# A change to a kernel

A Trainium2 kernel in raw Bass. Each change is traced through the code before it is run; then its result is given, and at the end why.

## The inputs

From the reference program:

~~~python
D_MODEL = 1024
BATCH = 1
SEQ = 256
DEPTH = 4
CHUNK = 64
QBLOCK = 128
ROPE_THETA = 10000.0
EPS = 1e-6
N_MIXERS = 3
N_A = (DEPTH + 2) // 3
N_B = (DEPTH + 1) // 3
N_C = DEPTH // 3
A_WIDTH = D_MODEL
CONV_WIDTH = 3
B_HEADS = 16
B_HEAD_DIM = 64
B_WIDTH = B_HEADS * B_HEAD_DIM
IDX_HEADS = 8
IDX_DIM = 64
IDX_ROPE_DIM = 32
TOPK_MAX = 256
B_IN_COLS = 4 * B_WIDTH + IDX_HEADS * IDX_DIM + IDX_DIM + IDX_HEADS
C_HEADS = 16
C_Q_LORA = 384
C_KV_LORA = 256
C_NOPE = 64
C_ROPE = 32
C_V = 64
C_QK = C_NOPE + C_ROPE
C_WIDTH = C_HEADS * C_V
C_IN_COLS = C_Q_LORA + C_KV_LORA + C_ROPE + C_WIDTH
DEPTH_2 = 2
N_MIXERS_2 = 2
EXPAND = 2
D_INNER = EXPAND * D_MODEL
POOL_WINDOWS = (2, 4, 8, 16)
N_POOL_GROUPS = len(POOL_WINDOWS)
POOL_GROUP_DIM = D_INNER // N_POOL_GROUPS
SB_HEADS = 16
SB_QK_DIM = 64
SB_V_DIM = D_INNER // SB_HEADS
SB_QK_WIDTH = SB_HEADS * SB_QK_DIM
Q_BLOCK = 128
RMS_EPS = 1e-6
N_POOL_LAYERS = (DEPTH_2 + 1) // 2
N_SB_LAYERS = DEPTH_2 // 2
def setup_inputs(seed=0):
    out = dict(first_inputs(seed))
    for name, value in second_inputs(seed + 1).items():
        if name != "x":
            out[name + "_2"] = value
    return out
def setup_inputs(seed=0):
    import zlib
    import numpy as np
    out = dict(_drawn_inputs(seed))
    spreads = {}
    factors = {'b_norm': 2.781,
     'b_q_norm': 8.0,
     'b_k_norm': 8.0,
     'c_norm': 8.0,
     'c_q_lat_norm': 8.0,
     'c_kv_lat_norm': 8.0,
     'c_q_norm': 8.0,
     'c_k_norm': 8.0,
     'norm_g_2': 4.042,
     'pool_scale_2': 7.192,
     'norm_f_2': 2.712}
    for name, (base, spread) in spreads.items():
        noise = np.random.default_rng([zlib.crc32(name.encode()), seed]).standard_normal(out[name].shape)
        drawn = base * np.exp(spread * noise) if base else spread * noise
        out[name] = __import__('jax').numpy.asarray(drawn.astype(out[name].dtype))
    for name, factor in factors.items():
        out[name] = (out[name] * factor).astype(out[name].dtype)
    return out
~~~

## The kernel

This version passes the check below. Parts that the changes do not touch are left out, as marked.

~~~python
from contextlib import ExitStack
import numpy as np
import concourse.bass as bass
from concourse import mybir
F32 = mybir.dt.float32
F32R = mybir.dt.float32r
I32 = mybir.dt.int32
ACT = mybir.ActivationFunctionType
ALU = mybir.AluOpType
ds = bass.ds
P = 128
D = 1024
T = 256
NK = D // P
NT = T // P
SLOT = 4096
# ... lines 17 to 21 left out
HEADS = 16
# ... lines 23 to 26 left out
A0, B0, C0, A1, P0, S0, END = 0, 10, 22, 36, 46, 62, 78
G_A, G_CW, G_CB, G_B, G_C, G_N2, G_NF = 0, 16, 64, 80, 88, 96, 112
G_QL, G_KVL, G_BQ, G_BK, G_CQ, G_CK, G_PS = 120, 123, 125, 126, 127, 128, 129
G_COLS = 145
C_ID, C_ONE, C_TRI, C_RB, C_RI, C_SEL1, C_SEL2, C_INV = 0, 128, 256, 384, 512, 640, 671, 701
C_COLS = 703
def shape_constants():
    c = np.zeros((P, C_COLS), np.float32)
# ... lines 35 to 37 left out
    for col, block, half, used in ((C_RB, 64, 32, 64), (C_RI, 64, 16, 32)):
        for b in range(0, P, block):
            for i in range(half):
                c[b + i + half, col + b + i] = -1.0
                c[b + i, col + b + i + half] = 1.0
# ... lines 43 to 56 left out
    head_sel = np.repeat(np.eye(HEADS), 64, 1).astype(np.float32)
    return c, chunk, stick, count.reshape(1, 4 * T), head_sel
class Chain:
    def __init__(self, eng, sem):
        self.eng, self.sem, self.n, self.reg, self.per = eng, sem, 0, None, 0
# ... lines 62 to 67 left out
    def enter(self, reg, first, per):
        self.reg, self.per, self.n, self.start = reg, per, self.n - first * per, self.n
    def leave(self, trips):
        self.reg, self.n = None, self.start + trips * self.per
def build(nc, a, out):
    ctx = ExitStack()
    with ctx:
        base = [16512]
        def at(name, shape, dt, offset):
            return nc.alloc_sbuf_tensor_at(name, shape, dt, offset=offset)
        def put(name, shape, dt=F32):
# ... lines 79 to 81 left out
            return at(name, shape, dt, offset)
        raw = [put(f"raw{i}", [P, SLOT]) for i in range(2)]
        whi = [put(f"whi{i}", [P, SLOT], F32R) for i in range(2)]
        wlo = [put(f"wlo{i}", [P, SLOT], F32R) for i in range(2)]
# ... lines 86 to 90 left out
        sqx = at("sqx", [P, 2 * NK, T], F32, xh_at)
        sqy = at("sqy", [P, 2 * NK, T], F32, yh_at)
        arena_at = base[0]
        arena = put("arena", [P, 48, T])
        tile_bytes = 4 * T
        y2h = at("y2h", [P, NK, T], F32R, arena_at)
        y2l = at("y2l", [P, NK, T], F32R, arena_at + 8 * tile_bytes)
        ySh = at("ySh", [P, NK, T], F32R, arena_at + 32 * tile_bytes)
        ySl = [at(f"ySl{i}", [P, 4, T], F32R, arena_at + 8 * i * tile_bytes) for i in range(2)]
# ... lines 100 to 105 stand in the diff
        vB = at("vB", [P, NT, 1024], F32, arena_at + 16 * tile_bytes)
        vC = at("vC", [P, NT, 1024], F32, arena_at + 32 * tile_bytes)
        vS = at("vS", [P, NT, 2048], F32, arena_at + 16 * tile_bytes)
        score = at("score", [P, W384], F32, arena_at + 37 * tile_bytes)
        relu = [at(f"relu{i}", [P, W384], F32, arena_at + 37 * tile_bytes + 4 * W384 * (i + 1)) for i in range(2)]
        head_sel = at("head_sel", [HEADS, 64 * HEADS], F32, arena_at + 42 * tile_bytes)
        head_selr = at("head_selr", [HEADS, 64 * HEADS], F32R, arena_at + 42 * tile_bytes)
        yrow = at("yrow", [P, NT, D], F32, arena_at + 16 * tile_bytes)
        count = at("count", [P, 4 * T], F32, arena_at + 43 * tile_bytes)
        cst = put("cst", [P, C_COLS])
        ident, ones, tri = (cst[:, c:c + P] for c in (C_ID, C_ONE, C_TRI))
        rotB, rotI = cst[:, C_RB:C_RB + P], cst[:, C_RI:C_RI + P]
# ... lines 118 to 124 left out
        wi = put("wi", [P, NT, 8])
# ... lines 126 to 129 left out
        sin_part = [at(f"sin_part{i}", [P, 2, T], F32, work_at + 8 * T * i) for i in range(2)]
        fh = at("fh", [HEADS, T], F32R, work_at + 16 * W384)
        fl = at("fl", [HEADS, T], F32R, work_at + 20 * W384)
        fac = put("fac", [P, 6, NT * HEADS])
# ... lines 134 to 138 left out
        acc = ctx.enter_context(nc.psum_tensor("acc", [P, 4, 512], F32))
        aux = ctx.enter_context(nc.psum_tensor("aux", [P, 4, 512], F32))
        sems = {}
        def sem(name):
            if name not in sems:
                sems[name] = ctx.enter_context(nc.semaphore(name))
            return sems[name]
        landed = [sem("landed0"), sem("landed1")]
        hi_ready, lo_ready = sem("hi_ready"), sem("lo_ready")
        unit_done = sem("unit_done")
        block = ctx.enter_context(nc.Block())
        def acc_tile(s, n):
            return acc[:, 2 * s + n // 2, (n % 2) * T:(n % 2) * T + T]
# ... lines 152 to 166 left out
        for first in (A0 + 8, B0 + 10, C0 + 12, A1 + 8):
            shapes[first] = shapes[first + 1] = (4, 1024)
        for first in (P0 + 12, S0 + 12):
            for u in range(first, first + 4):
# ... lines 171 to 173 left out
        def half_cut(u):
            k, c = unit_shape(u)
            return (k + 1) // 2 * c, k * c
        FILLERS = (("v", 1), ("z", 1), ("z", 2), ("v", 2), ("z", 3), ("v", 3))
        FILL = [(f, 4 * half, 4) for f in range(6) for half in range(2)]
        FILLED = (2, 4, 6, 8, 10, 12)
        def free_slot(eng, u):
            eng.wait_ge(lo_ready, 2 * u - 2)
        @block.sync
        def _(sp):
            def load(u, pieces):
                if u >= 2:
                    free_slot(sp, u)
                for dst, src in pieces:
                    sp.dma_start(dst, src).then_inc(landed[u % 2], 16)
            def slot(u, k, c):
                return raw[u % 2][:, 0:k * c].rearrange("p (k c) -> p k c", k=k)
            def rows(w, k0, k, c0, c):
                return w.rearrange("(k p) c -> p k c", p=P)[:, k0:k0 + k, c0:c0 + c]
            def plain(u, w, k0, c0):
                k, c = unit_shape(u)
                if k % 4 == 0:
                    cuts = [(i * k // 4, k // 4, 0, c) for i in range(4)]
                else:
                    cuts = [(0, k, i * c // 4, c // 4) for i in range(4)]
                load(u, [(slot(u, k, c)[:, ka:ka + kn, ca:ca + cn], rows(w, k0 + ka, kn, c0 + ca, cn))
# ... lines 200 to 205 stand in the diff
                        sp.wait_ge(lo_ready, guard)
                    for s in range(4):
# ... lines 208 to 249 stand in the diff
            u, dst = B0 + 1, slot(B0 + 1, 8, 136)
            load(u, [(dst[:, :, 0:64], rows(w, 0, 8, 4608, 64)), (dst[:, :, 64:128], rows(w, 0, 8, 4608, 64)),
                     (dst[:, 0:4, 128:136], rows(w, 0, 4, 4672, 8)), (dst[:, 4:8, 128:136], rows(w, 4, 4, 4672, 8))])
            for n in range(8):
                plain(B0 + 2 + n, w, 0, 512 * n)
# ... lines 255 to 279 left out
            for t in range(NT):
                sp.wait_ge(sem("row_ready"), t + 1)
                sp.wait_ge(sem("row_ready_v"), t + 1)
                sp.dma_start(out[0, t * P:(t + 1) * P, :], yrow[:, t, :]).then_inc(sem("stored"), 16)
            sp.wait_ge(sem("stored"), 16 * NT)
        @block.scalar
# ... lines 286 to 296 stand in the diff
                if q % 2:
                    ins.then_inc(hi_ready, 1)
# ... lines 299 to 305 stand in the diff
                if 1 in part:
                    split_half(u % 2, cut, end)
            def renorm(m, gain):
                if gain is not None:
                    for n in range(NK):
# ... lines 311 to 322 stand in the diff
                        .then_inc(sem("sq_ready"), 1)
            def root(m):
                act.wait_ge(sem("ms_ready"), m + 1)
                A(rT[:, 2:4], rT[:, 0:2], ACT.Sqrt).then_inc(sem("sd_ready"), 1)
            def y_high(count, dst, src):
                act.wait_ge(sem("y_ready"), count)
                A(dst, src, ACT.Copy).then_inc(sem("yh_ready"), 1)
            y_count = [0]
            def conv_layer(u0, m):
                cgS, zr, sz, yA = (arena[:, n, :] for n in (10, 12, 14, 17))
# ... lines 333 to 343 stand in the diff
                ky = 0 if m == 0 else 8
                for b in range(2):
                    step(b, 0, b, u0 + b)
                with act.Fori(1, 4) as i:
                    for b in range(2):
                        step(b, i, i * 2 + b, i * 2 + (u0 + b))
                y_count[0] += 8
                split(u0 + 10)
            renorm(0, G_A)
            split(1)
            root(0)
            conv_layer(A0, 0)
            def sines(tables, done):
                act.wait_ge(sem("angle_ready"), done)
                for n in tables:
                    A(table[:, n, :], work[:, n, 0:T], ACT.Sin).then_inc(sem("table_ready"), 1)
            sines((2, 3), 2)
            renorm(1, G_B)
# ... lines 362 to 366 left out
            def take_heads(u, rows, squares, t, gain):
                act.wait_ge(unit_done, u + 1)
                src = acc[rows, 2 * (u % 2):2 * (u % 2) + 2, :].rearrange("p b (n t) -> p (b n) t", n=2)
                A(squares, src, ACT.Square)
                A(arena[rows, t:t + 4, :], src, ACT.Copy, scale=G[rows, gain:gain + 1]).then_inc(sem("qk_raw"), 1)
            def head_root(n, dst):
                act.wait_ge(sem("hms_ready"), n)
                A(dst, mean, ACT.Sqrt).then_inc(sem("hsd_ready"), 1)
            def factor_high(n, src):
                act.wait_ge(sem("f_psum"), n)
                A(fh[:, :], src, ACT.Copy).then_inc(sem("fh_ready"), 1)
            ALL, K4, Q4, K64 = slice(0, P), slice(64, 96), slice(0, 96), slice(0, 64)
            take_heads(B0 + 2, ALL, sqy[:, 0:4, :], 0, G_BQ)
            split(B0 + 4)
            for h in range(8):
# ... lines 382 to 384 left out
                A(relu[h % 2][:, :], aux[:, h % 2, 0:W384], ACT.Relu).then_inc(sem("idx_relu"), 1)
                if h == 1:
                    take_heads(B0 + 3, ALL, sqy[:, 4:8, :], 4, G_BQ)
            split(B0 + 5)
            take_heads(B0 + 4, ALL, sqy[:, 8:12, :], 8, G_BK)
            split(B0 + 6)
            take_heads(B0 + 5, ALL, sqy[:, 12:16, :], 12, G_BK)
            head_root(1, fq)
            split(B0 + 7)
            act.wait_ge(sem("sel_in"), 16)
            A(head_selr[:, :], head_sel[:, :], ACT.Copy).then_inc(sem("sel_ready"), 1)
            A(ident16[:, :], ident[0:HEADS, 0:HEADS], ACT.Copy).then_inc(sem("sel_ready"), 1)
            def values(v, u, n, s):
                act.wait_ge(unit_done, u + 1)
                for t in range(NT):
                    A(v[:, t, 512 * n:512 * n + 512], acc[:, 2 * s + t, :], ACT.Copy,
# ... lines 401 to 407 left out
            def silu(t, n, count):
                act.wait_ge(sem("z_raw"), count)
                A(arena[:, t:t + n, :], arena[:, t:t + n, :], ACT.Silu).then_inc(sem("z_ready"), 1)
# ... lines 411 to 413 left out
            def softmax_heads(layer, last_out):
# ... lines 415 to 417 left out
                for i in range(HEADS + 2):
                    if i < HEADS:
                        L, st = logit_buf(i)
                        act.wait_ge(sem("logits"), h0 + i + 1)
                        A(L[:, 0:P], L[:, 0:P], ACT.Exp, bias=st[:, 0:1], scale=nfq[:, i:i + 1], accum_out=st[:, 2:3])\
                            .then_inc(sem("exp_ready"), 1)
                        A(L[:, P:W384], L[:, P:W384], ACT.Exp, bias=st[:, 1:2], scale=nfq[:, HEADS + i:HEADS + i + 1],
                          accum_out=st[:, 3:4]).then_inc(sem("exp_ready"), 1)
                    if 2 <= i <= HEADS + 1:
# ... lines 427 to 430 left out
                        A(work[:, 2 + h % 2, :], aux[:, 2 + h % 2, 0:W384], ACT.Copy)\
# ... lines 432 to 438 left out
            def latents(u, n0, count):
# ... lines 440 to 445 left out
                A(arena[:, 8 + n0:8 + n0 + count, :], src[:, 0:count, :], ACT.Square).then_inc(sem("lat_sq"), 1)
# ... lines 447 to 452 left out
            A(arena[K4, 13, :], arena[K4, 38, :], ACT.Square).then_inc(sem("lat_sq"), 1)
            act.wait_ge(sem("lms_ready"), 1)
            A(cf[:, LFAC:LFAC + 4], cf[:, LMEAN:LMEAN + 4], ACT.Sqrt).then_inc(sem("lsd_ready"), 1)
# ... lines 456 to 460 left out
            for n in range(4):
# ... lines 462 to 469 left out
                A(sqx[K64, 4 * n:4 * n + 4, :], src, ACT.Square).then_inc(sem("k_sq"), 1)
                split(C0 + 6 + n)
            act.wait_ge(sem("ssq_heads"), 3)
            for n in range(4):
                take_heads(C0 + 8 + n, Q4, sqx[Q4, 4 * n:4 * n + 4, :], 4 * n, G_CQ)
# ... lines 475 to 483 left out
            renorm(3, G_A + 8)
# ... lines 485 to 487 left out
            renorm(4, G_N2)
            split(P0 + 1)
            root(4)
            for i, (kind, g) in enumerate(POOL_UNITS):
                if kind == "x":
                    split(P0 + i + 2)
                elif kind == "z":
                    split(P0 + i + 2)
                    act.wait_ge(sem("z_raw"), 4 + g + 1)
                    A(arena[:, 39:43, :], arena[:, 39:43, :], ACT.Silu).then_inc(sem("z_ready"), 1)
                else:
                    y_count[0] += 1
                    dst = (yh if g < 2 else y2h)[:, 4 * (g % 2):4 * (g % 2) + 4, :]
                    y_high(y_count[0], dst, arena[:, 39:43, :])
                    split(P0 + i + 2)
                if (kind, g) in (("z", 0), ("mix", 0), ("mix", 1), ("mix", 2)):
                    n = g + (kind == "mix")
                    act.wait_ge(sem("pooled"), n + 1)
                    A(ph[:, :, :], pad[2][:, :, 16:16 + T], ACT.Copy).then_inc(sem("ph_ready"), 1)
# ... lines 507 to 509 left out
            renorm(5, G_N2 + 8)
# ... lines 511 to 520 left out
            for i in range(HEADS + 1):
# ... lines 522 to 525 left out
                if i < HEADS:
                    z, l = work[:, i % 2, :], work[:, 2 + i % 2, :]
                    act.wait_ge(sem("zs_ready"), i + 1)
                    me.link(A(l, z, ACT.Abs))
                    me.link(A(l, l, ACT.Exp, scale=-1.0))
                    A(l, l, ACT.Ln, bias=1.0).then_inc(sem("ln_ready"), 1)
                if i < 14:
                    split_quarter(S0 + 7 + i // 2, i % 2 * 2)
                if 1 <= i <= HEADS:
# ... lines 535 to 538 left out
                    A(work[:, 4 + h % 2, :], work[:, h % 2, :], ACT.Exp).then_inc(sem("a_ready"), 1)
# ... lines 540 to 550 left out
            for t in range(NT):
                act.wait_ge(sem("out_psum"), 2 * t + 1)
                A(yrow[:, t, 0:512], acc[:, 2 * t, :], ACT.Copy, scale=rT[:, 4 + t:5 + t])\
                    .then_inc(sem("row_ready"), 1)
        @block.vector
        def _(dve):
# ... lines 557 to 565 stand in the diff
                c = half_cut(u)[1] // 4
                c = slice(c * q, c * q + c)
                ins = TT(wlo[u % 2][:, c], raw[u % 2][:, c], whi[u % 2][:, c].bitcast(F32), ALU.subtract)
                if q % 2:
                    ins.then_inc(lo_ready, 1)
            def split(u, part=(0, 1)):
                cut, end = half_cut(u)
                if 0 in part:
                    dve.wait_ge(hi_ready, 2 * u + 1)
                    split_half(u % 2, 0, cut)
                if 1 in part:
# ... lines 577 to 586 stand in the diff
                            dve.wait_ge(unit_done, (A0, B0, C0, A1, P0, S0, END)[m])
                        dst = xT[:, 2 * c:2 * c + 2, :]
                        src = aux[:, c, :].rearrange("p (n t) -> p n t", n=2)
                        if m == 0:
                            V.tensor_copy(dst, src).then_inc(sem("x_ready"), 1)
                        else:
                            TT(dst, src, dst, ALU.add).then_inc(sem("x_ready"), 1)
                    if c and gain is not None:
                        dve.wait_ge(sem("x_ready"), 4 * m + c)
                        for n in (2 * c - 2, 2 * c - 1):
                            dve.wait_ge(sem("xh_ready"), 8 * m + n + 1)
                            STT(xl[:, n, :], xT[:, n, :], G[:, gain + n:gain + n + 1], xh[:, n, :].bitcast(F32),
                                ALU.mult, ALU.subtract).then_inc(sem("xl_ready"), 1)
                    if c and m == 6:
                        dve.wait_ge(sem("x_ready"), 4 * m + c)
# ... lines 602 to 609 stand in the diff
                me.link(TT(arena[:, 0:2, :], arena[:, 0:2, :], arena[:, 2:4, :], ALU.add))
                TT(arena[:, 0, :], arena[:, 0, :], arena[:, 1, :], ALU.add).then_inc(sem("sq_sum"), 1)
            def newton(x, ms, t):
                me.link(TT(t, x, x, ALU.mult))
                me.link(STT(t, t, -0.5, ms, ALU.mult, ALU.mult))
# ... lines 615 to 631 left out
            def take(u, t, name, scale=None, s=None):
                dve.wait_ge(unit_done, u + 1)
                for c in range(2):
                    src, dst = two(acc[:, 2 * (u % 2 if s is None else s) + c, :]), arena[:, t + 2 * c:t + 2 * c + 2, :]
                    if scale is None:
                        ins = TT(dst, src, rb, ALU.mult)
                    else:
                        ins = STT(dst, src, scale, rb, ALU.mult, ALU.mult)
                ins.then_inc(sem(name), 1)
            dve.wait_ge(sem("ga_psum"), 1)
            me.link(V.tensor_copy(G[:, 0:16], acc[:, 3, 0:16]))
            renorm(0, G_A)
# ... lines 644 to 649 left out
            def conv_layer(u0, j2, k):
                cgS, u0t, zr, bgr, sz, c1, g, yA = (arena[:, n, :] for n in (10, 11, 12, 13, 14, 15, 16, 17))
                w0 = G_CW + 24 * j2
                def col(n, j):
                    return G[:, ds(j + n, 1)]
                def step(b, j, u):
                    dve.wait_ge(unit_done, u + 1)
                    TT(zr, acc_tile(b, 3), r[:, :], ALU.mult).then_inc(sem("zr_ready"), 1)
                    dve.wait_ge(sem("cg_ready"), j + (8 * k + 1))
# ... lines 659 to 671 stand in the diff
                    step(b, b, u0 + b)
                with dve.Fori(1, 4) as i:
                    me.enter(i, 1, 6)
                    for b in range(2):
                        step(b, i * 2 + b, i * 2 + (u0 + b))
                me.leave(3)
            conv_layer(A0, 0, 0)
            split(A0 + 10)
            renorm(1, G_B)
# ... lines 681 to 691 left out
            V.tensor_copy(wi[:, :, :], aux[:, 1, T:T + 16].rearrange("p (t h) -> p t h", t=NT)).then_inc(sem("wi_ready"), 1)
            side, rot = [0], [0]
            def rope_sin(rows, sin, n):
# ... lines 695 to 697 left out
                src = two(aux[:, 2 + side[0] % 2, :])[rows, 0:n, :]
                by = sin[rows].rearrange("p (n t) -> p n t", n=1).broadcast_to([rows.stop - rows.start, n, T])
                TT(sin_part[rot[0] % 2][rows, 0:n, :], src, by, ALU.mult).then_inc(sem("side_used"), 1)
                side[0] += 1
                rot[0] += 1
            def spread_norm(rows, t, n_rope):
                dve.wait_ge(sem("side_psum"), side[0] + 1)
                dve.wait_ge(sem("rope_done"), n_rope)
                TT(arena[rows, t:t + 2, :], two(aux[:, 2 + side[0] % 2, :])[rows], arena[rows, t:t + 2, :], ALU.mult)\
                    .then_inc(sem("side_used"), 1)
                side[0] += 1
            def head_factor(n, dst, sums, coef, addend, post, const):
                dve.wait_ge(sem("ssq_heads"), n)
                for t in range(NT):
                    c = slice(HEADS * t, HEADS * t + HEADS)
                    ins = TS(mean[:, c], sums[:, c], coef[:, t:t + 1],
                             addend if isinstance(addend, float) else addend[:, t:t + 1], ALU.mult, ALU.add)
# ... lines 715 to 717 left out
                me.link(V.reciprocal(dst, dst))
                if post is None:
                    newton(dst, mean, scrap).then_inc(sem("hr_ready"), 1)
                    return
                me.link(newton(dst, mean, scrap))
                for t in range(NT):
                    c = slice(HEADS * t, HEADS * t + HEADS)
                    ins = TS(dst[:, c], dst[:, c], post[:, t:t + 1], const, ALU.mult, ALU.mult)
                if dst is fq:
# ... lines 727 to 729 left out
            def factor_low(n, src):
                dve.wait_ge(sem("fh_ready"), n)
                TT(fl[:, :], src, fh[:, :].bitcast(F32), ALU.subtract).then_inc(sem("fl_ready"), 1)
            ALL = slice(0, P)
# ... lines 734 to 738 left out
            for h in range(8):
                dve.wait_ge(sem("idx_relu"), h + 1)
                for t, (lo, hi) in enumerate(((0, P), (P, W384))):
                    w, src = wi[:, t, h:h + 1], relu[h % 2]
                    if h == 0:
                        dve.wait_ge(sem("wi_ready"), 1)
                        ins = TS(score[:, lo:hi], src[:, lo:hi], w, None, ALU.mult)
                    else:
                        ins = STT(score[:, lo:hi], src[:, lo:hi], w, score[:, lo:hi], ALU.mult, ALU.add)
# ... lines 748 to 758 left out
            def top64(lo, hi):
# ... lines 760 to 764 left out
                TS(pick[:, lo:hi], s, (HIDDEN + TAKEN) / 2, NEG, ALU.is_gt, ALU.mult).then_inc(sem("picked"), 1)
# ... lines 766 to 787 left out
            def gate(t, z0, bank, n):
# ... lines 789 to 791 left out
                TT(ytmp[:, :], acc[:, bank, 0:T], arena[:, z0 + t, :], ALU.mult).then_inc(sem("y_ready"), 1)
# ... lines 793 to 825 left out
            def latents_low(u, n0, count, done):
                dve.wait_ge(sem("lath_ready"), n0 + count)
                dve.wait_ge(sem("lat_sq"), done)
                for n in range(n0, n0 + count):
                    gain = G_QL + n if n < 3 else G_KVL + n - 3
                    STT(yl[:, n, :], acc_tile(u % 2, n - n0), G[:, gain:gain + 1], yh[:, n, :].bitcast(F32),
                        ALU.mult, ALU.subtract).then_inc(sem("latl_ready"), 1)
# ... lines 833 to 904 left out
            def pool_y_low(g):
                dve.wait_ge(sem("yh_ready"), 32 + g + 1)
                rows = slice(4 * (g % 2), 4 * (g % 2) + 4)
                hi, lo = (yh, yl) if g < 2 else (y2h, y2l)
# ... lines 909 to 941 left out
            renorm(5, G_N2 + 8)
# ... lines 943 to 955 left out
            for i in range(HEADS + 3):
# ... lines 957 to 972 left out
                if 1 <= i <= HEADS:
                    h = i - 1
                    dve.wait_ge(sem("c_psum"), h + 1)
                    TT(work[:, h % 2, :], work[:, h % 2, :], aux[:, 2 + h % 2, 0:W384], ALU.subtract)\
                        .then_inc(sem("expo_ready"), 1)
                if i >= 3:
# ... lines 979 to 982 left out
                    TT(ytmp[:, :], acc[:, h % 2, 0:T], arena[:, 32 + h, :], ALU.mult).then_inc(sem("y_ready"), 1)
# ... lines 984 to 991 left out
            for t in range(NT):
                dve.wait_ge(sem("out_psum"), 2 * t + 2)
                TS(yrow[:, t, 512:1024], acc[:, 2 * t + 1, :], rT[:, 4 + t:5 + t], None, ALU.mult)\
                    .then_inc(sem("row_ready_v"), 1)
        @block.gpsimd
        def _(pool):
            TT, TS = nc.gpsimd.tensor_tensor, nc.gpsimd.tensor_scalar
            me = Chain(pool, sem("pool_chain"))
            nc.gpsimd.memset(grow[:, :, :], 1.0).then_inc(sem("grow_clear"), 1)
            pool.dma_start(table[:, 3, :].bitcast(I32), a["positions"].broadcast_to([P, T]))\
                .then_inc(sem("pos_in"), 16)
            pool.dma_start(mask[:, :], a["chunk_mask"]).then_inc(sem("mask_in"), 16)
            pool.dma_start(head_sel[:, :], a["head_sel"]).then_inc(sem("sel_in"), 16)
            yl_n = [0]
            def y_low(dst, src, high):
                yl_n[0] += 1
                pool.wait_ge(sem("yh_ready"), yl_n[0])
                TT(dst, src, high.bitcast(F32), ALU.subtract).then_inc(sem("yl_ready"), 1)
            def conv_layer(k):
                cgS, u0t, zr, bgr, sz, c1, g, yA = (arena[:, n, :] for n in (10, 11, 12, 13, 14, 15, 16, 17))
                if k == 1:
# ... lines 1013 to 1017 left out
                with pool.Fori(0, 8) as j:
# ... lines 1019 to 1024 left out
                    TT(yl[:, ds(j, 1), :], yA, yh[:, ds(j, 1), :].bitcast(F32), ALU.subtract)\
# ... lines 1026 to 1028 left out
            pool.wait_ge(sem("cst_in"), 16)
            me.link(nc.gpsimd.tensor_copy(arena[:, 24, :], table[:, 3, :].bitcast(I32)))
            def angles(n):
                ang = arena[:, 25, :]
                me.link(TS(ang, arena[:, 24, :], cst[:, C_INV + n:C_INV + n + 1], None, ALU.mult))
                for s, quarter in ((0, 0.25), (1, 0.0)):
# ... lines 1035 to 1037 left out
                    me.link(TS(k_, k_, MAGIC, None, ALU.subtract))
# ... lines 1039 to 1044 left out
                        me.link(TS(w_, w_, float(np.pi / 2), None, ALU.add))
                    TS(w_, w_, -PI_SAFE, PI_SAFE, ALU.max, ALU.min).then_inc(sem("angle_ready"), 1)
            def token_squares(m):
                pool.wait_ge(sem("sq_ready"), 2 * m + 2)
                me.link(TT(arena[:, 0:4, :], arena[:, 0:4, :], arena[:, 4:8, :], ALU.add))
                me.link(TT(arena[:, 0:2, :], arena[:, 0:2, :], arena[:, 2:4, :], ALU.add))
                TT(arena[:, 0, :], arena[:, 0, :], arena[:, 1, :], ALU.add).then_inc(sem("sq_sum"), 1)
            angles(1)
            conv_layer(0)
            token_squares(1)
            angles(0)
            rope_n = [0]
            def rope(tiles, cos, rows, use):
                n = rope_n[0]
                by = cos[rows].rearrange("p (n t) -> p n t", n=1).broadcast_to(list(tiles.shape))
                pool.wait_ge(sem("side_psum"), use + 1)
                me.link(TT(tiles, tiles, by, ALU.mult))
                pool.wait_ge(sem("side_used"), use + 1)
                TT(tiles, tiles, sin_part[n % 2][rows, 0:tiles.shape[1], :], ALU.add).then_inc(sem("rope_done"), 1)
                rope_n[0] += 1
            ALL, K4, Q4 = slice(0, P), slice(64, 96), slice(0, 96)
# ... lines 1066 to 1071 left out
            def y_parts(hi, lo):
                pool.wait_ge(sem("y_ready"), yl_n[0] + 1)
                nc.gpsimd.tensor_copy(hi, ytmp[:, :]).then_inc(sem("yh_ready"), 1)
                y_low(lo, ytmp[:, :], hi)
# ... lines 1076 to 1093 left out
            mid = slice(16, 16 + T)
            pool.wait_ge(sem("pad_clear"), 1)
            for g in range(4):
                pool.wait_ge(sem("xb_taken"), 2 * g + 2)
                src = 0
                for n in range(ORDER[g] + 1):
                    w, lo = 2 ** n, 2 ** (n + 1) - 1
                    dst = 1 + n % 2
                    me.link(TT(pad[dst][:, :, lo:16 + T], pad[src][:, :, lo:16 + T],
                               pad[src][:, :, lo - w:16 + T - w], ALU.add))
                    src = dst
# ... lines 1105 to 1107 left out
                TT(pad[2][:, :, mid], pad[src][:, :, mid], pad[0][:, :, mid], ALU.subtract).then_inc(sem("pooled"), 1)
                pool.wait_ge(sem("ph_ready"), g + 1)
                TT(pl[:, :, :], pad[2][:, :, mid], ph[:, :, :].bitcast(F32), ALU.subtract).then_inc(sem("pl_ready"), 1)
# ... lines 1111 to 1114 left out
            for h in range(HEADS):
                hi, lo = (yh[:, h], yl[:, h]) if h < 8 else (ySh[:, h - 8], ySl[h // 4 - 2][:, h % 4])
                y_parts(hi, lo)
            pool.wait_ge(sem("stick_in"), 16)
        @block.tensor
        def _(pe):
# ... lines 1121 to 1126 left out
            def w_view(u, k, c):
                return (whi[u % 2][:, 0:k * c].rearrange("p (k c) -> p k c", k=k),
                        wlo[u % 2][:, 0:k * c].rearrange("p (k c) -> p k c", k=k))
            def unit(u, tiles, h, l, before=None, k0=0, first=True, part=None):
                K, C = unit_shape(u)
# ... lines 1132 to 1140 stand in the diff
                    for n, (o, c, m) in enumerate(tiles):
                        ins = three(o, wh[:, k, c:c + m], wl[:, k, c:c + m], h[:, k0 + k, :], l[:, k0 + k, :],
                                    first and k == 0 and n % 2 == 0)
                if ka + kn == K:
                    ins.then_inc(unit_done, 1)
            def in_tiles(s):
                return [(acc_tile(s, n), P * n, P) for n in range(4)]
            def x_wait(m):
                def before(k):
                    pe.wait_ge(sem("xl_ready"), 8 * m + k + 1)
                    if k == 6 and m == 0:
                        transpose_parameters()
                        pe.wait_ge(sem("cst_in"), 16)
                return before
            def square_sums(m):
                if m < 6:
                    pe.wait_ge(sem("sq_sum"), m + 1)
                for n in range(1 if m < 6 else NK):
                    if m == 6 and n % 4 == 0:
                        pe.wait_ge(sem("sq_ready"), 2 * m + 1 + n // 4)
                    for t in range(NT):
# ... lines 1162 to 1169 left out
            def spread(m):
                pe.wait_ge(sem("rt_ready"), m + 1)
                for t in range(NT):
                    ins = mm(aux[:, 1, t * P:t * P + P], rT[:, 4 + t:5 + t].broadcast_to([P, P]), ident, True)
                ins.then_inc(sem("r_psum"), 1)
            def out_unit(u, k0, h, l, wait, first):
                unit(u, [(aux_tile(n), P * n, P) for n in range(NK)], h, l, wait, k0=k0, first=first)
            def last_out_unit(u, k0, h, l, before):
                wh, wl = w_view(u, 4, 1024)
                pe.wait_ge(lo_ready, 2 * u + 2)
                before()
                for n in range(NK):
                    c = slice(P * n, P * n + P)
                    for k in range(4):
                        ins = three(aux_tile(n), wh[:, k, c], wl[:, k, c], h[:, k0 + k, :], l[:, k0 + k, :], False)
                    if n % 2 and n < NK - 1:
# ... lines 1186 to 1198 stand in the diff
                nc.tensor.transpose(aux[:, 2, 0:P], grow[:, 0, :], ident)
                nc.tensor.transpose(aux[:, 2, P:P + 18], grow[0:18, 1, :], ident[0:18, 0:18]).then_inc(sem("g_psum"), 1)
            def out_pair(u, y0):
                out_unit(u, 0, yh, yl, lambda kt: pe.wait_ge(sem("yl_ready"), y0 + kt + 1), True)
                last_out_unit(u + 1, 4, yh, yl, lambda: pe.wait_ge(sem("yl_ready"), y0 + 8))
            def conv_layer(u0, m, k, y0):
                unit(u0, in_tiles(0), xh, xl, x_wait(m))
                square_sums(m)
                unit(u0 + 1, in_tiles(1), xh, xl, spread_late(m))
                whv, wlv = zip(*(w_view(b, 8, 512) for b in range(2)))
                with pe.Fori(1, 4) as i:
                    for b in range(2):
                        pe.wait_ge(sem("acc_free"), i * 2 + (8 * k + b - 1))
                        for kt in range(8):
                            if kt in (0, 4):
                                pe.wait_ge(lo_ready, i * 4 + (2 * (u0 + b) + 1 + kt // 4))
# ... lines 1215 to 1219 left out
                out_pair(u0 + 8, y0)
            conv_layer(A0, 0, 0, 0)
# ... lines 1222 to 1225 left out
            for k in range(8):
                if k in (0, 4):
                    pe.wait_ge(lo_ready, 2 * u + 1 + k // 4)
# ... lines 1229 to 1239 left out
            def rotate(tiles, rot, rows, out_rows):
                o = side_bank()
                mm(o[0:out_rows, 0:T * tiles.shape[1]], rot[rows, 0:out_rows], tiles, True)\
                    .then_inc(sem("side_psum"), 1)
            def token_sums(dst, squares, rows, by, first):
                n_by = by.shape[1]
                return [(dst[:, HEADS * t + n_by * i:HEADS * t + n_by * i + n_by],
                         squares[rows, i, t * P:t * P + P], by, first and t == 0 and i == 0)
                        for t in range(NT) for i in range(squares.shape[1])]
# ... lines 1249 to 1252 left out
            def between(products, signal, first, each):
                def before(k):
                    for p in products[max(0, k - first) * each:max(0, k - first + 1) * each]:
                        ins = mm(*p)
                        if p is products[-1] and signal:
                            ins.then_inc(sem(signal), 1)
                return before
            def factors_by_head(n, src, o):
                pe.wait_ge(sem("hr_ready"), n)
                for t in range(NT):
                    ins = nc.tensor.transpose(o[:, t * P:t * P + P], src[:, HEADS * t:HEADS * t + HEADS], ident)
# ... lines 1264 to 1270 left out
            ALL, K4, Q4, K64 = slice(0, P), slice(64, 96), slice(0, 96), slice(0, 64)
            pair_ones = cst[:, C_SEL2 + 14:C_SEL2 + 16]
# ... lines 1273 to 1277 left out
            for t in range(NT):
                ins = nc.tensor.transpose(aux[:, 1, T + 8 * t:T + 8 * t + 8], ytmp[0:8, t * P:t * P + P],
                                          ident[0:8, 0:8])
# ... lines 1281 to 1286 left out
            for h in range(8):
# ... lines 1288 to 1290 left out
                t, rows = 32 + h // 2, slice(64 * (h % 2), 64 * (h % 2) + 64)
                o = aux[:, h % 2, :]
                mm(o[:, 0:P], arena[rows, t, 0:P], arena[rows, 36, 0:P], True)
                mm(o[:, P:W384], arena[rows, t, P:T], arena[rows, 36, :], True).then_inc(sem("idx_s"), 1)
# ... lines 1295 to 1306 left out
            def v_unit(u, s, k0=0, kn=8):
                wh, wl = w_view(u, 8, 512)
                for k in range(k0, k0 + kn):
                    if k in (0, 4):
                        pe.wait_ge(lo_ready, 2 * u + 1 + k // 4)
# ... lines 1312 to 1333 left out
            def softmax_heads(layer, q, k, v):
                h0 = HEADS * layer
                for i in range(HEADS + 3):
# ... lines 1337 to 1351 left out
                    if i >= 3:
                        h = i - 3
                        t, rows = h // 2, slice(64 * (h % 2), 64 * (h % 2) + 64)
# ... lines 1355 to 1392 left out
            def ukv(n):
                u = C0 + 4 + n
                wh, wl = w_view(u, 2, 512)
                for k in range(2):
                    pe.wait_ge(lo_ready, 2 * u + 1 + k)
# ... lines 1398 to 1480 left out
            for i in range(HEADS + 2):
# ... lines 1482 to 1487 left out
                if 1 <= i <= HEADS:
# ... lines 1489 to 1492 left out
                    o, sp = aux[:, 2 + h % 2, :], work[:, 2 + h % 2, :]
                    mm(o[:, 0:T], tri, sp[:, 0:T], True)
                    mm(o[:, P:T], ones, sp[:, T:W384], False)
                    mm(o[:, T:W384], tri, sp[:, T:W384], False).then_inc(sem("c_psum"), 1)
# ... lines 1497 to 1516 left out
            for h in range(3):
                hi, lo = (yh[:, 4 * h:4 * h + 4], yl[:, 4 * h:4 * h + 4]) if h < 2 else (ySh[:, 0:4], ySl[0])
# ... lines 1519 to 1551 left out
~~~

## The check

Each version is built for the chip and then run in the instruction-level simulator with its race detector on. The run must end, and the outputs must be finite and agree with the reference within bounds. A version can fail by a data race, a semaphore race, a deadlock, NaN or inf, wrong values, a read of memory that it has not written, or a refusal by the build. The simulator fills memory that was never written with NaN and refuses most reads of bytes that still belong to an earlier tile.

## Change 1, to the kernel above

~~~diff
--- before.py
+++ after.py
@@ -100,6 +100,7 @@
         pad = [at(f"pad{i}", [P, 4, T + 16], F32, arena_at + (16 + 5 * i) * tile_bytes) for i in range(3)]
         ph = at("ph", [P, 4, T], F32R, arena_at + 31 * tile_bytes)
         pl = at("pl", [P, 4, T], F32R, arena_at + 35 * tile_bytes)
+        raw_third = at("raw_third", [P, SLOT], F32, arena_at + 32 * tile_bytes)
         upad = at("upad", [P, T + 2], F32, arena_at + 18 * tile_bytes)
         xrow = at("xrow", [P, NT, D], F32, arena_at)
         grow = at("grow", [P, 2, P], F32, arena_at + 22 * tile_bytes)
@@ -200,6 +201,14 @@
                          for ka, kn, ca, cn in cuts])
             def conv_layer(u0, j):
                 src = a["a_w_in"][j].rearrange("(k p) (s c) -> s p k c", p=P, s=4)
+                quad = a["a_w_in"][j].rearrange("(k p) (s c) -> p k s c", p=P, s=4)
+                def first_tile(k):
+                    return sp.dma_start(raw[0][:, 512 * k:512 * k + 512].rearrange("p (s c) -> p s c", s=4),
+                                        quad[:, k, :, 0:P])
+                def whole(dst, f, signal):
+                    to = dst[:, :].rearrange("p (k c) -> p k c", k=8)
+                    for s in range(4):
+                        sp.dma_start(to[:, :, s * P:s * P + P], src[s][:, :, f * P:f * P + P]).then_inc(signal, 16)
                 def step(b, f, guard):
                     dst = slot(b, 8, 512)
                     if guard is not None:
@@ -208,42 +217,25 @@
                         sp.dma_start(dst[:, :, s * P:s * P + P], src[s][:, :, ds(f * P, P)])\
                             .then_inc(landed[b], 16)
                 if u0 == 0:
-                    dst = slot(0, 8, 512)
-                    for k, signal in ((0, sem("first_half")), (4, landed[0])):
-                        for s in range(4):
-                            sp.dma_start(dst[:, k:k + 4, s * P:s * P + P], src[s][:, k:k + 4, 0:P]).then_inc(signal, 16)
-                    small_inputs(False)
-                    step(1, 1, None)
+                    for k in range(8):
+                        first_tile(k).then_inc(sem(f"first_in{k // 2}"), 16)
+                    sp.dma_start(cst[:, P:C_COLS], a["constants"][:, P:C_COLS]).then_inc(sem("cst_in"), 16)
+                    whole(raw[1], 1, landed[1])
+                    whole(raw_third, 2, landed[0])
+                    step(1, 3, 4)
                 else:
                     for b in range(2):
                         step(b, b, 2 * (u0 + b) - 2)
-                with sp.Fori(1, 4) as i:
+                with sp.Fori(2 if u0 == 0 else 1, 4) as i:
                     for b in range(2):
                         step(b, i * 2 + b, i * 4 + 2 * (u0 + b) - 2)
                 for h in range(2):
                     plain(u0 + 8 + h, a["a_w_out"][j], 4 * h, 0)
-            def small_inputs(first):
-                rows = ((G_A, "a_norm", 16), (G_CW, "a_conv_w", 48), (G_CB, "a_conv_b", 16), (G_B, "b_norm", 8),
-                        (G_C, "c_norm", 8), (G_N2, "norm_g_2", 16), (G_NF, "norm_f_2", 8),
-                        (G_QL, "c_q_lat_norm", 3), (G_KVL, "c_kv_lat_norm", 2))
-                for col, name, c in rows[:1] if first else rows[1:]:
-                    sp.dma_start(grow[col:col + c, 0, :], a[name].rearrange("(n c) -> n c", c=P))\
-                        .then_inc(sem("a_norm_in" if first else "grow_in"), 16)
-                if first:
-                    return
-                others = [(grow[g:g + 1, 0, 64 * half:64 * half + 64], a[name])
-                          for half in range(2) for g, name in ((G_BQ, "b_q_norm"), (G_BK, "b_k_norm"))]
-                others += [(grow[G_CQ:G_CQ + 1, 0, 0:96], a["c_q_norm"]), (grow[0:1, 1, 0:96], a["c_k_norm"]),
-                           (grow[17:18, 1, 0:64], a["c_k_norm"][:, 0:64]),
-                           (grow[1:17, 1, :], a["pool_scale_2"].rearrange("(n c) -> n c", c=P))]
-                for dst, src in others:
-                    sp.dma_start(dst, src).then_inc(sem("grow_in"), 16)
             sp.dma_start(ident, a["constants"][:, C_ID:C_ID + P]).then_inc(sem("ident_in"), 16)
-            for t in range(NT):
-                sp.dma_start(xrow[:, t, :], a["x"][0, t * P:(t + 1) * P, :]).then_inc(sem("x_in"), 16)
-            sp.dma_start(cst[:, P:C_COLS], a["constants"][:, P:C_COLS]).then_inc(sem("cst_in"), 16)
-            sp.wait_ge(sem("grow_clear"), 1)
-            small_inputs(True)
+            for half in range(2):
+                c = slice(512 * half, 512 * half + 512)
+                for t in range(NT):
+                    sp.dma_start(xrow[:, t, c], a["x"][0, t * P:(t + 1) * P, c]).then_inc(sem(f"x_in{half}"), 16)
             conv_layer(A0, 0)
             w = a["b_w_in"][0]
             plain(B0, w, 0, 4096)
@@ -286,11 +278,30 @@
         def _(act):
             me = Chain(act, sem("act_chain"))
             A = nc.scalar.activation
-            def split_half(b, lo, hi):
-                A(whi[b][:, lo:hi], raw[b][:, lo:hi], ACT.Copy).then_inc(hi_ready, 1)
+            def small_inputs(first):
+                rows = ((G_A, "a_norm", 16), (G_CW, "a_conv_w", 48), (G_CB, "a_conv_b", 16), (G_B, "b_norm", 8),
+                        (G_C, "c_norm", 8), (G_N2, "norm_g_2", 16), (G_NF, "norm_f_2", 8),
+                        (G_QL, "c_q_lat_norm", 3), (G_KVL, "c_kv_lat_norm", 2))
+                for col, name, c in rows[:1] if first else rows[1:]:
+                    act.dma_start(grow[col:col + c, 0, :], a[name].rearrange("(n c) -> n c", c=P))\
+                        .then_inc(sem("a_norm_in" if first else "grow_in"), 16)
+                if first:
+                    return
+                others = [(grow[g:g + 1, 0, 64 * half:64 * half + 64], a[name])
+                          for half in range(2) for g, name in ((G_BQ, "b_q_norm"), (G_BK, "b_k_norm"))]
+                others += [(grow[G_CQ:G_CQ + 1, 0, 0:96], a["c_q_norm"]), (grow[0:1, 1, 0:96], a["c_k_norm"]),
+                           (grow[17:18, 1, 0:64], a["c_k_norm"][:, 0:64]),
+                           (grow[1:17, 1, :], a["pool_scale_2"].rearrange("(n c) -> n c", c=P))]
+                for dst, src in others:
+                    act.dma_start(dst, src).then_inc(sem("grow_in"), 16)
+            act.wait_ge(sem("grow_clear"), 1)
+            small_inputs(True)
+            small_inputs(False)
+            def split_half(b, lo, hi, third=False):
+                A(whi[b][:, lo:hi], (raw_third if third else raw[b])[:, lo:hi], ACT.Copy).then_inc(hi_ready, 1)
             def split_quarter(u, q):
                 if q == 0:
-                    act.wait_ge(landed[u % 2], 64 * (u // 2 + 1))
+                    act.wait_ge(landed[u % 2], 64 * (u // 2 + u % 2))
                     act.wait_ge(unit_done, u - 1)
                 c = half_cut(u)[1] // 4
                 ins = A(whi[u % 2][:, c * q:c * q + c], raw[u % 2][:, c * q:c * q + c], ACT.Copy)
@@ -299,7 +310,7 @@
             def split(u, part=(0, 1)):
                 cut, end = half_cut(u)
                 if 0 in part:
-                    act.wait_ge(landed[u % 2], 64 * (u // 2 + 1))
+                    act.wait_ge(landed[u % 2], 64 * (u // 2 + u % 2))
                     if u >= 2:
                         act.wait_ge(unit_done, u - 1)
                     split_half(u % 2, 0, cut)
@@ -311,12 +322,11 @@
                         act.wait_ge(sem("x_ready"), 4 * m + n // 2 + 1)
                         A(xh[:, n, :], xT[:, n, :], ACT.Copy, scale=G[:, gain + n:gain + n + 1])\
                             .then_inc(sem("xh_ready"), 1)
-                        if m == 0 and n == 3:
-                            act.wait_ge(sem("first_half"), 64)
-                            split_half(0, 0, half_cut(0)[0])
-                if m == 0:
-                    act.wait_ge(landed[0], 64)
-                    split_half(0, *half_cut(0))
+                        if m == 0 and n % 2:
+                            q = n // 2
+                            act.wait_ge(sem(f"first_in{q}"), 32)
+                            A(whi[0][:, 1024 * q:1024 * q + 1024], raw[0][:, 1024 * q:1024 * q + 1024], ACT.Copy)\
+                                .then_inc(sem("first_hi") if q % 2 == 0 else hi_ready, 1)
                 for n in range(2):
                     act.wait_ge(sem("x_ready"), 4 * m + 2 * n + 2)
                     A(arena[:, 4 * n:4 * n + 4, :], xT[:, 4 * n:4 * n + 4, :], ACT.Square)\
@@ -333,11 +343,12 @@
                 def step(b, i, j, u):
                     act.wait_ge(unit_done, u + 1)
                     A(cgS, acc_tile(b, 1), ACT.Copy).then_inc(sem("cg_ready"), 1)
-                    act.wait_ge(landed[b], i * 64 + 64 * (u0 // 2 + 2))
-                    split_half(b, 0, SLOT // 2)
+                    act.wait_ge(landed[b], i * 64 + 64 * (u0 // 2 + 1 + b))
+                    third = isinstance(u, int) and u == A0
+                    split_half(b, 0, SLOT // 2, third)
                     act.wait_ge(sem("zr_ready"), ky + j + 1)
                     A(sz, zr, ACT.Silu).then_inc(sem("sz_ready"), 1)
-                    split_half(b, SLOT // 2, SLOT)
+                    split_half(b, SLOT // 2, SLOT, third)
                     act.wait_ge(sem("y_ready"), y0 + j + 1)
                     A(yh[:, ds(j, 1), :], yA, ACT.Copy).then_inc(sem("yh_ready"), 1)
                 y0 = y_count[0]
@@ -557,9 +568,17 @@
             me = Chain(dve, sem("dve_chain"))
             V = nc.vector
             TT, TS, STT = V.tensor_tensor, V.tensor_scalar, V.scalar_tensor_tensor
-            def split_half(b, lo, hi):
-                TT(wlo[b][:, lo:hi], raw[b][:, lo:hi], whi[b][:, lo:hi].bitcast(F32), ALU.subtract)\
-                    .then_inc(lo_ready, 1)
+            def split_half(b, lo, hi, third=False):
+                TT(wlo[b][:, lo:hi], (raw_third if third else raw[b])[:, lo:hi], whi[b][:, lo:hi].bitcast(F32),
+                   ALU.subtract).then_inc(lo_ready, 1)
+            def first_quarter(q):
+                c = slice(1024 * q, 1024 * q + 1024)
+                if q % 2 == 0:
+                    dve.wait_ge(sem("first_hi"), q // 2 + 1)
+                else:
+                    dve.wait_ge(hi_ready, q // 2 + 1)
+                TT(wlo[0][:, c], raw[0][:, c], whi[0][:, c].bitcast(F32), ALU.subtract)\
+                    .then_inc(sem("first_lo") if q % 2 == 0 else lo_ready, 1)
             def split_quarter(u, q):
                 if q % 2 == 0:
                     dve.wait_ge(hi_ready, 2 * u + 1 + q // 2)
@@ -577,10 +596,10 @@
                     dve.wait_ge(hi_ready, 2 * u + 2)
                     split_half(u % 2, cut, end)
             def renorm(m, gain):
-                if m == 0:
-                    dve.wait_ge(sem("x_psum"), 1)
                 for c in range(5):
                     if c < 4:
+                        if m == 0:
+                            dve.wait_ge(sem("x_psum"), c + 1)
                         if m and c < 3:
                             dve.wait_ge(sem("out_bank"), 3 * (m - 1) + c + 1)
                         elif m:
@@ -602,8 +621,8 @@
                         for n in (2 * c - 2, 2 * c - 1):
                             TS(arena[:, 40 + n, :], xT[:, n, :], G[:, G_NF + n:G_NF + n + 1], None, ALU.mult)\
                                 .then_inc(sem("xg_ready"), 1)
-                    if m == 0 and c in (2, 4):
-                        split(0, (c // 4,))
+                    if m == 0 and c:
+                        first_quarter(c - 1)
             def token_squares(m):
                 dve.wait_ge(sem("sq_ready"), 2 * m + 2)
                 me.link(TT(arena[:, 0:4, :], arena[:, 0:4, :], arena[:, 4:8, :], ALU.add))
@@ -659,13 +678,14 @@
                     TT(u0t, cgS, acc_tile(b, 2), ALU.mult).then_inc(sem("u0_ready"), 1)
                     TT(bgr, acc_tile(b, 0), r[:, :], ALU.mult).then_inc(sem("acc_free"), 1)
                     dve.wait_ge(hi_ready, u * 2 + 5)
-                    split_half(b, 0, SLOT // 2)
+                    third = isinstance(u, int) and u == A0
+                    split_half(b, 0, SLOT // 2, third)
                     dve.wait_ge(sem("u_ready"), j + (8 * k + 1))
                     me.link(TS(c1, upad[:, 2:T + 2], col(w0 + 16, j), col(G_CB + 8 * j2, j), ALU.mult, ALU.add))
                     me.link(STT(c1, upad[:, 1:T + 1], col(w0 + 8, j), c1, ALU.mult, ALU.add))
                     me.link(STT(c1, upad[:, 0:T], col(w0, j), c1, ALU.mult, ALU.add))
                     dve.wait_ge(hi_ready, u * 2 + 6)
-                    split_half(b, SLOT // 2, SLOT)
+                    split_half(b, SLOT // 2, SLOT, third)
                     dve.wait_ge(sem("gate_ready"), j + (8 * k + 1))
                     TT(yA, c1, g, ALU.mult).then_inc(sem("y_ready"), 1)
                 for b in range(2):
@@ -1132,9 +1152,13 @@
                 wh, wl = w_view(u, K, C)
                 ka, kn = part or (0, K)
                 for k in range(ka, ka + kn):
-                    if k == 0:
+                    if u == 0 and k % 4 == 0:
+                        pe.wait_ge(sem("first_lo"), k // 4 + 1)
+                    if u == 0 and k % 4 == 2:
+                        pe.wait_ge(lo_ready, k // 4 + 1)
+                    if u and k == 0:
                         pe.wait_ge(lo_ready, 2 * u + 1)
-                    if k == (K + 1) // 2:
+                    if u and k == (K + 1) // 2:
                         pe.wait_ge(lo_ready, 2 * u + 2)
                     if before:
                         before(k)
@@ -1186,13 +1210,17 @@
                         ins.then_inc(sem("out_bank"), 1)
                 ins.then_inc(unit_done, 1)
             pe.wait_ge(sem("ident_in"), 16)
-            pe.wait_ge(sem("x_in"), 32)
             for n in range(NK):
+                if n % 4 == 0:
+                    pe.wait_ge(sem(f"x_in{n // 4}"), 32)
                 for t in range(NT):
                     ins = nc.tensor.transpose(aux_tile(n)[:, t * P:t * P + P], xrow[:, t, n * P:n * P + P], ident)
-            ins.then_inc(sem("x_psum"), 1)
-            pe.wait_ge(sem("a_norm_in"), 16)
-            nc.tensor.transpose(acc[:, 3, 0:16], grow[0:16, 0, :], ident[0:16, 0:16]).then_inc(sem("ga_psum"), 1)
+                if n % 2:
+                    ins.then_inc(sem("x_psum"), 1)
+                if n == 1:
+                    pe.wait_ge(sem("a_norm_in"), 16)
+                    nc.tensor.transpose(acc[:, 3, 0:16], grow[0:16, 0, :], ident[0:16, 0:16])\
+                        .then_inc(sem("ga_psum"), 1)
             def transpose_parameters():
                 pe.wait_ge(sem("grow_in"), 16 * 16)
                 pe.wait_ge(sem("x_ready"), 3)
~~~

### Trace

1. Hunks in diff order.
 - Adds `raw_third`, [P, 4096] F32 at `arena_at + 32 * tile_bytes`.
 - Sync queue, layer A0: eight `first_tile` DMAs into `raw[0]` on `first_in0..3`; `cst` moved; `whole` into `raw[1]` (`landed[1]`) and into `raw_third` (`landed[0]`); `step(1, 3, 4)`; the loop starts at 2.
 - `small_inputs` leaves the sync queue, with its `grow_clear` wait; x arrives by column halves on `x_in0/1`.
 - Scalar: issues `small_inputs`; `landed` counts become `u // 2 + u % 2`; unit 0 is split in quarters with `first_hi`; unit 2 is split from `raw_third`.
 - Vector: `first_quarter` with `first_lo`; `x_psum` counted per bank; unit 2's low part read from `raw_third`.
 - Tensor: `unit` waits for unit 0 by quarters; `x_psum` four times; the `a_norm` transpose moves to n == 1.

2. Counts on `landed`. Unit 0 no longer uses `landed[0]`. The four `whole` pieces of unit 2 bring it to 64, and `act.wait_ge(landed[b], i * 64 + 64 * (u0 // 2 + 1 + b))` asks, for u0 = 0, b = 0, i = 0, for 64. For b = 1 it asks for 128: unit 1 gave 64 and `step(1, 3, 4)` gives 64 more. At i = 1, b = 0 the count is 128, which is unit 4 from the first loop trip. At A1 = 36, b = 0, i = 0 the count is 64 * 19: units 2, 4, ..., 38 are nineteen loads. For b = 1 it is 64 * 20: units 1, 3, ..., 39 are twenty. `split(1)` waits for 64 * (0 + 1). These agree.

3. Can two loads sharing one `landed` semaphore overlap? Unit 3's load waits for `lo_ready >= 4`, so unit 1 is split and its 64 has landed. Unit 4's load is loop trip i = 2, b = 0, guard 4 * 2 + 0 - 2 = 6, which means unit 2 is split from `raw_third`. Unit 5 uses guard 8, so unit 3 is split. At i = 3, unit 6 waits for 10, so unit 4 is done. The last trip gives unit 7 guard 12. No overlap, and `raw[0]` and `raw[1]` are reused only after their readers.

4. Counts for unit 0's quarters. Each `first_in{q}` gets two DMAs of 16, and ACT waits for 32. Quarters 0 and 2 increment `first_hi`; 1 and 3 increment `hi_ready`, so unit 0 still leaves `hi_ready` at 2. DVE waits `first_hi >= 1`, `hi_ready >= 1`, `first_hi >= 2`, `hi_ready >= 2`, and increments `first_lo`, `lo_ready`, `first_lo`, `lo_ready`. PE waits at k = 0, 2, 4, 6 for `first_lo` 1, `lo_ready` 1, `first_lo` 2, `lo_ready` 2. A quarter is 1024 columns, two k-tiles of 512; the bounds match. `lo_ready` ends at 2, the old total.

5. Does the new order of startup waits form a cycle? ACT waits for `grow_clear`, which Pool's memset gives unconditionally, then issues the parameter DMAs. PE after n = 1 waits for `a_norm_in`, which ACT has issued. DVE waits for `ga_psum`, then for `x_psum >= c + 1`; PE gives the first at n = 1, just before the `a_norm` transpose. ACT's quarter q follows `xh` tile 2q + 1, which needs `x_ready` from DVE's bank q; DVE's `first_quarter(c - 1)` comes after bank c's copy. Each wait leads to an earlier signal, so there is no cycle. Each x transpose bank is counted after both its tiles are written, so PE and DVE meet on no `aux` bank, and the `a_norm` output lies in `acc` bank 3, which unit 0 does not write.

6. New operands. `raw_third` is an F32 SBUF source for `activation` and `tensor_tensor`, the same dtype as `raw`. `first_tile` pairs [P, 4, 128] with [p, s, 128]; `whole` pairs [P, 8, 128] slices with [p, k, 128] sources. Partitions are in dim 0 throughout, as the Trainium skill's SBUF page requires.

7. Bytes of `raw_third`. With T = 256, `tile_bytes` is 1024. SLOT = 4096 F32 is 16384 bytes per partition, 16 tiles, so the range is arena tiles 32 to 47 on all 128 partitions. It ends exactly at the end of the 48-tile arena, so it is in bounds. Who else writes there early?
 `xrow` is tiles 0 to 7; `grow` is tiles 22 and up to 23 (1024 bytes); the conv tiles are 10 to 17 and `upad` starts at 18. Pool's `angles` uses tiles 24 and 25 and others whose definitions are left out.
 `head_sel` is declared `at("head_sel", [HEADS, 64 * HEADS], F32, arena_at + 42 * tile_bytes)`: 1024 F32 = 4096 bytes, tiles 42 to 45, partitions 0 to 15. That range lies inside `raw_third`.

8. When is `head_sel` written? Pool's printed opening is `memset(grow...)`, the `positions` DMA, the `mask` DMA, then `pool.dma_start(head_sel[:, :], a["head_sel"]).then_inc(sem("sel_in"), 16)`. No Pool wait precedes it. Sync issues `whole(raw_third, 2, landed[0])` after only DMA starts; the printed path from `ident` through x, `first_tile`, `cst` and `whole(raw[1], ...)` holds no wait, and the old `grow_clear` wait is gone. The only printed wait on `sel_in` is ACT's `act.wait_ge(sem("sel_in"), 16)` in layer B. So does anything order the two DMAs? Their queues differ, Pool and sync, and the DMA page of the Trainium skill says nothing orders DMAs across engines and that only a completion semaphore does. No such semaphore is waited on. Both DMAs write partitions 0 to 15, raw_third float columns 2560 to 3583 (byte 10240 on).

9. Consequences of that overlap. ACT and DVE also read these columns in `split_half(0, SLOT // 2, SLOT, third)` after `landed[0]` only, again unordered with the `head_sel` write. Whichever DMA lands last, one buffer is damaged: either unit 2's weights hold selector ones, or `head_sel` holds weights when ACT copies it to `head_selr`. In the former kernel these tiles were not touched by layer A's loads, so the early `head_sel` load was harmless there.

10. Weighing. The counts, the quarter split and the startup order close. The certain fault is the unordered write-write pair between the Pool `head_sel` DMA and the sync `raw_third` DMAs; it is present on every schedule since no wait stands between them, and it arises at the start, before wrong values could reach an output. The forecast is a data race reported by the detector, with spoiled head selectors or weights as the later effect.

Verdict before the run: it fails with a data race (chance of passing: 4 in 100).

### Result

The version failed with a data race.

~~~text
RaceCondition: Single-core race (core 0)
WRITE(raw_third_73) without proper synchronization with prior op WRITE(head_sel_83) that updates sel_in to 16, but this WRITE only waited on sel_in >= 0. Both are SDMA packets (numbered per (queue, engine) ring, over the whole run, in the order their producers registered them): prior is packets on SWDGE queue 0 (qPoolDynamic) engines 0,1,2,3,4,5,6,7,8,9,10,11,12,13,14,15 (#2 on engine 0); current is packets on HWDGE queue of SP (qSPDynamicHW) engines 0,1,2,3,4,5,6,7,8,9,10,11,12,13,14,15 (#18 on engine 0): different DMA queues, and nothing but a waited semaphore orders packets across queues. R [cut]
Prior Instruction I-3577 :  PL DMACopy out=[dt.float32@head_sel_83_set:[[1024, 16], [1, 1024]]] in=[dt.float32@in_head_sel_set:[[1024, 16], [1, 1024]]] queue=qPoolDynamic mode=Copy oob_is_err=True cce_op=AluOpType.bypass single_packet=False ant_dge_precooked=False  update:S[sel_in]+=16
Current Instruction I-127 :  SP DMACopy out=[dt.float32@raw_third_73_set:[[4096, 128], [512, 8], [1, 128]]] in=[dt.float32@in_a_w_in_set+256:[[4096, 128], [524288, 8], [1, 128]]] queue=qSPDynamicHW mode=Copy oob_is_err=True cce_op=AluOpType.bypass single_packet=False ant_dge_precooked=True  update:S[landed0]+=16
~~~

## Trying a fix

Steps 7 to 9 found it: prior I-3577 loads `head_sel` on the Pool queue (`sel_in`), current I-127 loads `raw_third` on the SP queue (`landed0`), which waits for `sel_in` 0. The selectors must land after unit 2's last read, `lo_ready` 6; the message is cut after its queue explanation.

~~~diff
--- before.py
+++ after.py
@@ -1022,5 +1022,4 @@
                 .then_inc(sem("pos_in"), 16)
             pool.dma_start(mask[:, :], a["chunk_mask"]).then_inc(sem("mask_in"), 16)
-            pool.dma_start(head_sel[:, :], a["head_sel"]).then_inc(sem("sel_in"), 16)
             yl_n = [0]
             def y_low(dst, src, high):
@@ -1072,4 +1071,6 @@
             angles(1)
             conv_layer(0)
+            pool.wait_ge(lo_ready, 6)
+            pool.dma_start(head_sel[:, :], a["head_sel"]).then_inc(sem("sel_in"), 16)
             token_squares(1)
             angles(0)
~~~

`lo_ready` 6 follows both DVE halves of unit 2, and through `hi_ready` 6 also the ACT reads and the landed load. Pool waits only after `conv_layer(0)`, so its work for unit 2's step cannot be held up, and ACT asks for `sel_in` later, in layer B. The remaining risk is a left-out early write to tiles 32 to 47, such as a temporary of `angles`, or another fault hidden by the first. Chance of passing: 80 in 100.

The patched version passed the check.

The run confirms the repair in the simulator; the patched version was not run on a chip. It cures the fault: the load waits for unit 2's splits. It gives up the early selector load. The wait may repeat order that `conv_layer(0)`, partly left out, already gives. That `lo_ready` 6 marks the end of unit 2 rests on DVE's split of unit 1, which is not among the printed lines; the printed guards count it that way. "The selectors must land after" holds only while the two names share bytes; separate bytes would also do. No other printed place needs mending.

## Why change 1 failed

The deciding rule is the message's: only a waited semaphore orders packets across DMA queues. The Trainium skill's DMA page agrees that nothing orders DMAs across the 16 engines. Before the change no printed layer A write reached tiles 42 to 45, which protected the early load.

A chip could give wrong values: if weights land last, `head_selr` is built from them; if the selector lands after the weights but before unit 2 is split, those weights are wrong (not run).

The trace in hindsight. The verdict was right. Step 8 decided it, with the overlap from step 7. Recounted, columns 2560 to 3583 and byte 10240 hold, as do the `landed` counts (nineteen and twenty loads at A1), the guards 4, 6, 8, 10 and 12 and the quarter totals.

Step 7's "tiles 22 and up to 23 (1024 bytes)" is false: `grow` is 2 * 128 floats, 1024 bytes, which is tile 22 alone. Step 9's "Whichever DMA lands last, one buffer is damaged" goes too far: a selector that lands after unit 2 is split leaves both uses intact. Its "after `landed[0]` only" is also false: ACT's second half waits for `zr_ready` too, and DVE's waits for `hi_ready`, but neither wait covers `sel_in`. Step 5's "after bank c's copy" holds for c = 1 to 3; at c = 4 there is no copy. The race stands either way.

Step 7 noted that the other tiles of `angles` are left out; the verdict does not need them. The patched version keeps the counts and startup order of steps 2 to 5, so its pass is consistent with them in the simulator.

To carry over. When a new buffer is aliased over an arena from the kernel's start, compare its byte range with every other name placed there, including constants loaded early. Two DMAs into the same bytes, on one queue or on two, need the first one known complete before the second is issued, as by a wait on its completion semaphore, directly or, as in the patch, through a chain of waits.
